# One transformer layer step for prompt and sample tokens, with final norm

A Trainium2 kernel in Tile, and a series of changes to it. Each change is traced through the code, then its result is given.

The kernel keeps 320 token columns on chip and streams the weight blocks of the projections from HBM, the first six through `raw0` and the rest through `wraw`, into `wsplit`, where the scalar and vector engines split them into a high and a low F32R part. `block` sums three matmuls per chunk of 128 features in one of three `acc` banks, and `tick` releases attention and spatial-gating steps after each group of up to eight chunks. Attention heads, gating units, the merge of both branches and a feed-forward part in three slices lead to the residual tiles `hs`. The final norm sums squares over partitions with matmuls, forms the inverse root, multiplies `hs` by it in `times` and sends the product out in `store`. Tracked reads and writes of each tile give the semaphore waits between engines, and `keep` holds the closing instructions in the printed order.

## The inputs

The reference program's inputs, by name, type and shape:

~~~text
x_prompt: float32 [1, 256, 2048]
x_sample: float32 [1, 64, 2048]
cache_k: float32 [1, 1, 256, 8, 128]
cache_v: float32 [1, 1, 256, 8, 128]
norm_mix: float32 [1, 2048]
w_in: float32 [1, 2048, 9216]
b_gate: float32 [1, 4096]
sgu_norm: float32 [1, 1024]
w_spatial: float32 [1, 8, 128, 128]
b_spatial: float32 [1, 8, 128]
w_branch_a: float32 [1, 1024, 2048]
w_branch_b: float32 [1, 1024, 2048]
w_out: float32 [1, 2048, 2048]
norm_ffn: float32 [1, 2048]
w_gate_up: float32 [1, 2048, 11264]
w_down: float32 [1, 5632, 2048]
norm_final: float32 [2048]
~~~

## The kernel

This version passes the check below.

~~~python
from contextlib import ExitStack
import concourse.bass as bass
import concourse.tile as tile
from concourse import mybir
from concourse.masks import make_identity
from concourse._compat import with_exitstack
F32 = mybir.dt.float32
F32R = mybir.dt.float32r
AF = mybir.ActivationFunctionType
ALU = mybir.AluOpType
P = 128
TP = 256
TS = 64
T = TP + TS
D = 2048
KD = D // P
H = 8
HALF = 8
FF = 5632
KF = FF // P
SLICES = ((0, 16), (16, 16), (32, 12))
PAST = 256
EPS = 1e-6
NEG = -1.0e30
QSCALE = 128.0 ** -0.5
WARM = 10
START_BUFS = 8
@with_exitstack
def stream_step(ctx: ExitStack, tc: tile.TileContext, xT, w_in, w_a, w_b, w_out, w_gu, w_down,
                gains, ws_t, bs, ck_t, cv, y_t, k_t, v_t, sv_t):
    nc = tc.nc
    pool = lambda name, bufs=1, **kw: ctx.enter_context(tc.tile_pool(name=name, bufs=bufs, **kw))
    const = pool("const")
    wraw = pool("wraw", 3)
    wsplit = pool("wsplit", 4)
    big = pool("big")
    tmp = pool("tmp", 2)
    psum = pool("psum", space=bass.MemoryType.PSUM)
    def acc():
        return psum.tile([P, 512], F32, tag="acc", bufs=3, name="acc")
    def aux():
        return psum.tile([P, 512], F32, tag="aux", bufs=4, name="aux")
    def aux1():
        return psum.tile([P, 512], F32, tag="aux1", bufs=1, name="aux1")
    state = {"tick": 0}
    later: dict[int, list] = {}
    def at(tick, fn, *a):
        assert tick > state["tick"], (tick, state["tick"])
        later.setdefault(tick, []).append((fn, a))
    def tick():
        state["tick"] += 1
        for fn, a in later.pop(state["tick"], ()):
            fn(*a)
    def weights(src, n, view=lambda t: t):
        raw = wraw.tile([P, HALF * P], F32, tag="raw", name="raw")
        d = nc.sync.dma_start(out=view(raw[:, : n * P]), in_=src)
        if state["tick"] < 4:
            tc.keep_in_program_order(d)
        wh = wsplit.tile([P, HALF * P], F32R, tag="wh", name="wh")
        wl = wsplit.tile([P, HALF * P], F32R, tag="wl", name="wl")
        nc.scalar.copy(out=wh[:, : n * P], in_=raw[:, : n * P])
        nc.vector.tensor_tensor(out=wl[:, : n * P], in0=raw[:, : n * P],
                                in1=wh[:, : n * P].bitcast(F32), op=ALU.subtract)
        return wh, wl
    def product(ps, w, j, x, first, last):
        wh, wl = w
        a, b = wh[:, j * P : (j + 1) * P], wl[:, j * P : (j + 1) * P]
        nc.tensor.matmul(ps[:, :T], a, x[0], start=first, stop=False, skip_group_check=True)
        nc.tensor.matmul(ps[:, :T], a, x[1], start=False, stop=False, skip_group_check=True)
        nc.tensor.matmul(ps[:, :T], b, x[0], start=False, stop=last, skip_group_check=True)
    def block(src, act, on=None):
        ps = acc()
        nk = len(act)
        if on is not None:
            nc.scalar.copy(out=ps[:, :T], in_=on)
        for k0 in range(0, nk, HALF):
            n = min(HALF, nk - k0)
            w = weights(src[:, k0 * P : (k0 + n) * P], n)
            for j in range(n):
                product(ps, w, j, act[k0 + j], on is None and k0 + j == 0, k0 + j == nk - 1)
            tick()
        return ps[:, :T]
    def slot(tag):
        return big.tile([P, T], F32R, tag=tag, bufs=32, name=tag)
    def pair(name):
        return big.tile([P, 2 * T], F32, tag="D", bufs=8, name=name)
    def halves(n, name):
        out, both = [], []
        for i in range(n):
            if i % 2 == 0:
                t = pair(name)
                both.append(t)
            out.append(t[:, i % 2 * T : (i % 2 + 1) * T])
        return out, both
    def split(tag, src):
        hi, lo = slot(tag), slot(tag)
        nc.scalar.copy(out=hi, in_=src)
        nc.vector.tensor_tensor(out=lo, in0=src, in1=hi.bitcast(F32), op=ALU.subtract)
        return hi, lo
    def gained(tag, src, gain):
        hi, lo = slot(tag), slot(tag)
        nc.scalar.activation(out=hi, in_=src, func=AF.Copy, scale=gain)
        nc.vector.scalar_tensor_tensor(out=lo, in0=src, scalar=gain, in1=hi.bitcast(F32),
                                       op0=ALU.mult, op1=ALU.subtract)
        return hi, lo
    def t320(tag, bufs=2, dt=F32):
        return tmp.tile([P, T], dt, tag=tag, bufs=bufs, name=tag)
    const.tile([P, 48], F32, name="margin")
    gain = const.tile([P, 88], F32, name="gain")
    nc.scalar.dma_start(out=gain, in_=gains)
    g_mix, g_ffn, g_fin = gain[:, 0:16], gain[:, 16:32], gain[:, 32:48]
    g_sgu, b_gate = gain[:, 48:56], gain[:, 56:88]
    eps_t = const.tile([P, 1], F32, name="eps_t")
    nc.gpsimd.memset(eps_t, EPS)
    mhalf = const.tile([P, T // 32], F32, name="mhalf")
    nc.gpsimd.memset(mhalf, -0.5)
    warm = const.tile([P, 1], F32, name="warm")
    nc.scalar.activation(out=warm, in_=eps_t, func=AF.Square)
    share = const.tile([P, 1], F32, name="share")
    nc.gpsimd.memset(share, 1.0 / D)
    ident = const.tile([P, P], F32, name="ident")
    make_identity(nc, ident)
    class Norm:
        def __init__(self, name, total, width):
            self.name, self.width = name, width
            self.total, self.part, self.turned = total, t320("ev"), t320("bb")
        def fold(self, n):
            src = self.total if n == 64 else self.part
            dst = self.part if n == 64 else self.turned
            nc.scalar.copy(out=dst[0:n], in_=src[n : 2 * n])
            return lambda: nc.vector.tensor_tensor(out=dst[0:n], in0=src[0:n], in1=dst[0:n], op=ALU.add)
        def root(self):
            c = t320("ev")
            nc.vector.transpose(out=c[0:32], in_=self.turned[0:32])
            ms, col = (const.tile([P, T // 32], F32, tag=t, name=t) for t in ("ms", "root"))
            nc.vector.tensor_reduce(out=ms[0:32], in_=c[0:32].rearrange("t (b p) -> t b p", p=32),
                                    axis=mybir.AxisListType.X, op=ALU.add)
            nc.vector.tensor_scalar(out=ms[0:32], in0=ms[0:32], scalar1=1.0 / self.width, scalar2=EPS,
                                    op0=ALU.mult, op1=ALU.add)
            nc.gpsimd.tensor_tensor(out=col[0:32], in0=ms[0:32], in1=mhalf[0:32], op=ALU.pow)
            self.col = col
        def spread(self):
            for q in range(32, P, 32):
                tc.keep_in_program_order(nc.scalar.copy(out=self.col[q : q + 32], in_=self.col[0:32]))
            r = const.tile([P, T], F32, tag="rms", bufs=2, name=self.name)
            tc.keep_in_program_order(nc.vector.transpose(
                out=r, in_=self.col.unsqueeze(2).broadcast_to([P, T // 32, 32])))
            return r
    def norm(name, total, width):
        r = Norm(name, total, width)
        r.fold(64)()
        r.fold(32)()
        r.root()
        return r
    class Squares:
        def __init__(self, name):
            self.total = const.tile([P, T], F32, tag="total", bufs=2, name=name)
            self.n = 0
        def add(self, src, engine=None):
            if self.n == 0:
                nc.scalar.activation(out=self.total, in_=src, func=AF.Square)
            else:
                sq = t320("sq", 1)
                nc.scalar.activation(out=sq, in_=src, func=AF.Square)
                (engine or nc.gpsimd).tensor_tensor(out=self.total, in0=self.total, in1=sq, op=ALU.add)
            self.n += 1
    w_qkv = w_in[0 : 3 * H].rearrange("(b h) p k -> b p h k", h=H)
    xs = []
    first = [[acc(), acc()], [aux(), aux()], [aux(), aux()]]
    totx = const.tile([P, T], F32, tag="total", bufs=2, name="totx")
    xp = [pair("x") for _ in range(KD // 2)]
    dummy = aux1()
    unit = nc.const_aps.tensor(1.0, [P, P], F32)
    for _ in range(WARM):
        nc.tensor.matmul(dummy[:, :P], unit, unit, start=True, stop=True)
    def load_x(c, n):
        nc.sync.dma_start(out=xp[c // 2].rearrange("p (c t) -> p c t", c=2)[:, c % 2 : c % 2 + n, :],
                          in_=xT[:, c : c + n, :])
    def load_w(b, c, n):
        raw = spool.tile([P, HALF * P], F32, tag="raw0", bufs=START_BUFS, name="raw0")
        nc.sync.dma_start(out=raw[:, : 2 * n * P].rearrange("p (h k) -> p h k", h=2),
                          in_=w_qkv[b, :, 0:2, c * P : (c + n) * P])
        return raw
    def split_w(raw, n, chunks=None):
        w = ws[-1] if chunks and chunks.start else tuple(
            wsplit.tile([P, HALF * P], F32R, tag=t, name=t) for t in ("wh", "wl"))
        r, h, l = (t[:, : 2 * n * P].rearrange("p (h k) -> p h k", h=2) for t in (raw, *w))
        if chunks:
            r, h, l = (t[:, :, chunks.start * P : chunks.stop * P] for t in (r, h, l))
        nc.scalar.copy(out=h, in_=r)
        nc.vector.tensor_tensor(out=l, in0=r, in1=h.bitcast(F32), op=ALU.subtract)
        return w
    def use_w(b, wh, wl, c, n):
        for w, parts, last in ((wh, (0, 1), False), (wl, (0,), True)):
            for j in range(n):
                for h in range(2):
                    for i in parts:
                        nc.tensor.matmul(first[b][h][:, :T], w[:, (h * n + j) * P : (h * n + j + 1) * P],
                                         xs[c + j][i], start=not last and c + j + i == 0,
                                         stop=last and c + j == KD - 1)
    def x_split(c, n):
        for m in range(c, c + n):
            xs.append(gained("A", xp[m // 2][:, m % 2 * T : (m % 2 + 1) * T], g_mix[:, m : m + 1]))
    def squares(c, n):
        for x in xp[c // 2 : (c + n) // 2]:
            if x is xp[0]:
                nc.scalar.activation(out=sqx, in_=x, func=AF.Square)
            else:
                s = spool.tile([P, 2 * T], F32, tag="xx", bufs=1, name="xx")
                nc.scalar.activation(out=s, in_=x, func=AF.Square)
                nc.vector.tensor_tensor(out=sqx, in0=sqx, in1=s, op=ALU.add)
    ENGINES = {mybir.EngineType.SP, mybir.EngineType.Activation, mybir.EngineType.DVE, mybir.EngineType.PE}
    got = {}
    STEPS = ((0, 2), (2, 2), (4, 4), (8, 4), (12, 4))
    with tc.tile_pool(name="start", bufs=1) as spool, tc.manual_schedule(engines=ENGINES):
        sqx = spool.tile([P, 2 * T], F32, name="sqx")
        load_x(0, 2)
        raws = {(0, 0): load_w(0, 0, 2)}
        for b, c in ((1, 0), (2, 0)):
            raws[b, c] = load_w(b, c, 2)
        for i, (c, n) in enumerate(STEPS[1:], 1):
            for m in range(c, c + n, 2):
                load_x(m, 2)
            if c == 8:
                load_x(12, 2)
                load_x(14, 2)
            for b in range(3):
                raws[b, c] = load_w(b, c, n)
            if c == 8:
                break
        for b in range(3):
            raws[b, 12] = load_w(b, 12, 4)
        for c, n in STEPS:
            ws = []
            if c == 0:
                x_split(0, 1)
                ws.append(split_w(raws[0, 0], n, slice(0, 1)))
                x_split(1, 1)
                split_w(raws[0, 0], n, slice(1, 2))
            else:
                x_split(c, n)
                ws.append(split_w(raws[0, c], n))
            if c == 12:
                squares(12, 4)
                nc.vector.tensor_tensor(out=totx, in0=sqx[:, :T], in1=sqx[:, T:], op=ALU.add)
                rx = Norm("rx", totx, D)
            for b, k in ((1, 64), (2, 32)):
                add = rx.fold(k) if c == 12 else lambda: None
                ws.append(split_w(raws[b, c], n))
                add()
            for b in range(3):
                use_w(b, *ws[b], c, n)
            if c in (2, 4, 8):
                squares(0 if c == 2 else c, 4)
            if c == 12:
                rx.root()
    attn = {}
    att_ctx = ExitStack()
    apool = att_ctx.enter_context(tc.tile_pool(name="attn", bufs=1))
    wst = apool.tile([P, H, P], F32, name="wst")
    bsb = apool.tile([P, H, P], F32, name="bsb")
    wso = apool.tile([P, H // 2, P], F32, name="wso")
    nc.gpsimd.memset(wso, 0.0)
    def gate_load():
        tc.keep_in_program_order(nc.sync.dma_start(out=wst.rearrange("p g t -> p (g t)"), in_=ws_t))
        nc.gpsimd.memset(wst[64:128, :, 0:64], 0.0)
        by_pair = ws_t.rearrange("p (g j t) -> j p g t", j=2, t=P)
        for j in range(2):
            r = slice(j * TS, (j + 1) * TS)
            nc.gpsimd.dma_start(out=wso[r, :, r], in_=by_pair[j, 0:TS, :, 0:TS])
    def bias_load():
        tc.keep_in_program_order(
            nc.gpsimd.dma_start(out=bsb.rearrange("p g t -> p (g t)"), in_=bs.to_broadcast([P, H * P])))
    Z, KT = 384, T + PAST
    mdiag = apool.tile([P, P], F32, name="mdiag")
    nc.gpsimd.memset(mdiag, 0.0)
    nc.gpsimd.affine_select(out=mdiag, in_=mdiag, pattern=[[-1, P]], base=0, channel_multiplier=1,
                            compare_op=ALU.is_gt, fill=NEG)
    mown = apool.tile([P, TS], F32, name="mown")
    wown = apool.tile([P, P], F32, name="wown")
    nc.gpsimd.memset(wown, 0.0)
    ROWS = (slice(0, TS), slice(TS, P))
    for r in ROWS:
        nc.gpsimd.tensor_copy(mown[r, :], mdiag[r, r])
    def att_new(p):
        attn[p] = {"q": apool.tile([P, 2, T], F32, tag="q", bufs=2, name="q"),
                   "k": apool.tile([P, 2, KT], F32, tag="k", bufs=2, name="k"),
                   "v": apool.tile([P, 2, T], F32, tag="v", bufs=2, name="v")}
    U16 = mybir.dt.uint16
    def planes(name, n):
        return pair(name)[:, 0:n].bitcast(U16).rearrange("p (w n) -> p w n", w=2)
    def apart(to, src):
        nc.scalar.copy(out=to, in_=src.bitcast(U16).rearrange("p (n w) -> p w n", w=2))
    def turn(src):
        to = planes("turned", src.shape[2])
        flat = lambda t: t.rearrange("p w n -> p (w n)")
        tc.keep_in_program_order(nc.sync.dma_start(
            out=flat(to).rearrange("p (b r) -> p b r", r=P), in_=flat(src), transpose=True))
        return to
    def together(to, src):
        nc.vector.tensor_copy(to.bitcast(U16).rearrange("p (n w) -> p w n", w=2), src)
    def att_keys(p):
        d = (nc.sync if p else nc.gpsimd).dma_start(
            out=attn[p]["k"][:, :, T:KT],
            in_=ck_t[:, 2 * p * PAST : (2 * p + 2) * PAST].rearrange("p (h t) -> p h t", h=2))
        if p:
            tc.keep_in_program_order(d)
    def att_rows(p):
        cvt = attn[p]["cv"] = apool.tile([P, 2, 2, P], F32, tag="cv", name="cv")
        tc.keep_in_program_order(nc.sync.dma_start(out=cvt.rearrange("p i h d -> p i (h d)"),
                                                   in_=cv[:, :, 2 * p * P : (2 * p + 2) * P]))
    def parts(src, engine=None):
        n = src.free_size()
        hi, lo = (slot("B")[:, 0:n] for _ in range(2))
        view = lambda t: t.rearrange("p (j d) -> p j d", j=src.shape[1]) if len(src.shape) == 3 else t
        nc.scalar.copy(out=view(hi), in_=src)
        (engine or nc.vector).tensor_tensor(out=view(lo), in0=src, in1=view(hi.bitcast(F32)), op=ALU.subtract)
        return hi, lo
    THREE = ((0, 0), (0, 1), (1, 0))
    def att_parts(p):
        s = attn[p]
        s["qp"] = parts(s["q"][:, :, P:TP])
        s["kp"] = [parts(s["k"][:, j, 0:TP]) for j in range(2)]
        own = s["qs"] = slot("B")[:, 0 : 4 * TS].rearrange("p (j w t) -> p j w t", j=2, w=2)
        new = s["q"][:, :, TP:T]
        nc.scalar.copy(out=own[:, :, 0], in_=new)
        nc.vector.tensor_tensor(out=own[:, :, 1], in0=new, in1=own[:, :, 0].bitcast(F32), op=ALU.subtract)
    def att_past(p):
        s = attn[p]
        s["ks"] = [parts(s["k"][:, j, TP:KT], nc.gpsimd if p or j == 0 else nc.vector) for j in range(2)]
    def att_scores(p):
        s = attn[p]
        q, k, qp = s["q"], s["k"], s["qp"]
        za, zs = (aux(), aux()), (aux(), aux())
        for j in range(2):
            nc.tensor.matmul(za[j][:, 0:P], q[:, j, 0:P], k[:, j, 0:P], start=True, stop=True)
            for a, b in THREE:
                nc.tensor.matmul(za[j][:, P:Z], qp[a][:, j * P : (j + 1) * P], s["kp"][j][b], start=a + b == 0, stop=a == 1)
        for j in range(2):
            for b in range(2):
                nc.tensor.matmul(zs[j][:, 0 : KT - TP], s["qs"][:, j].rearrange("p w t -> p (w t)"), s["ks"][j][b],
                                 start=b == 0, stop=b == 1)
        z = s["z"] = pair("z0"), pair("z1")[:, 0 : Z + TS]
        for j in range(2):
            diag = [t[:, 0:Z].rearrange("p (i t) -> p i t", i=3)[:, 0:3:2, :] for t in (z[j], za[j])]
            nc.vector.tensor_tensor(out=diag[0], in0=diag[1], in1=mdiag.unsqueeze(1).broadcast_to([P, 2, P]), op=ALU.add)
            nc.vector.tensor_copy(z[j][:, P : 2 * P], za[j][:, P : 2 * P])
        low = t320("mg", 1)
        for j, r in enumerate(ROWS):
            nc.scalar.copy(out=low[r, :], in_=zs[j][ROWS[1 - j], 0:T])
        for j, r in enumerate(ROWS):
            nc.vector.tensor_tensor(out=z[0][r, Z:], in0=zs[j][r, TS : TS + PAST], in1=low[r, TS:], op=ALU.add)
            nc.vector.tensor_tensor(out=z[1][r, Z:], in0=zs[j][r, 0:TS], in1=low[r, 0:TS], op=ALU.add)
        nc.vector.tensor_tensor(out=z[1][:, Z:], in0=z[1][:, Z:], in1=mown, op=ALU.add)
        if p == 0:
            tc.keep_in_program_order(nc.scalar.preload_act_table_set("natural_log_exp_and_others"))
        es = []
        for zz in z:
            e = pair("e")[:, : zz.shape[1]]
            nc.scalar.activation(out=e, in_=zz, func=AF.Abs)
            nc.scalar.activation(out=e, in_=e, func=AF.Exp, scale=-1.0)
            nc.scalar.activation(out=e, in_=e, func=AF.Ln, bias=1.0)
            nc.vector.scalar_tensor_tensor(out=e, in0=zz, scalar=0.0, in1=e, op0=ALU.max, op1=ALU.add)
            es.append(e)
        for j, lo, hi, begin in ((0, 0, P, 0.0), (0, P, Z, 0.0), (1, 0, P, 0.0), (1, P, Z, 0.0),
                                 (1, Z, Z + TS, 0.0), (0, Z, Z + PAST, es[1][:, Z : Z + 1])):
            back = es[j][:, lo:hi][:, ::-1]
            nc.vector.tensor_tensor_scan(out=back, data0=unit[:, 0:1].broadcast_to([P, hi - lo]), data1=back,
                                         initial=begin, op0=ALU.mult, op1=ALU.add)
        for zz, e in zip(z, es):
            nc.vector.tensor_tensor(out=zz, in0=zz, in1=e, op=ALU.subtract)
        nc.scalar.activation(out=z[0], in_=z[0], func=AF.Exp)
        nc.scalar.activation(out=z[1][:, 0:Z], in_=z[1][:, 0:Z], func=AF.Exp)
        for r in ROWS:
            nc.scalar.activation(out=wown[r, r], in_=z[1][r, Z:], func=AF.Exp)
        y = s["wp"] = planes("wp0", 5 * P), planes("wp1", 4 * P)
        apart(y[0], z[0])
        apart(y[1][:, :, 0:Z], z[1][:, 0:Z])
        apart(y[1][:, :, Z:], wown)
    def att_turn(p, what):
        s = attn[p]
        s[what] = [turn(t) for t in ((s["vp"],) if what == "vt" else s["wp"])]
    def att_join(p, what):
        s = attn[p]
        t = s[what]
        if what == "vt":
            av = s["av"] = apool.tile([P, 5 * P], F32, tag="av", name="av")
            together(av, t[0])
            s["ap"] = parts(av[:, 0 : 4 * P].rearrange("p (j d) -> p j d", j=2)[:, :, 0:P])
        else:
            wt = s["wt"] = apool.tile([P, 9 * P], F32, tag="wt", name="wt")
            together(wt[:, 0 : 5 * P], t[0])
            together(wt[:, 5 * P :], t[1])
            s["tp"] = [parts(wt[:, j * 5 * P : j * 5 * P + TP]) for j in range(2)]
    def att_out(p):
        s = attn.pop(p)
        wt, av, cvt = s["wt"], s["av"], s["cv"]
        po = aux1(), aux()
        mm = lambda out, a, b, first, last: nc.tensor.matmul(out, a, b, start=first, stop=last, skip_group_check=True)
        mm(po[0][:, TP : TP + P], av[:, 4 * P :], wt[:, 8 * P :], True, False)
        for j, r in enumerate(ROWS):
            for i in range(2):
                lo = Z + i * P + j * TS
                mm(po[0][:, TP + j * TS : TP + (j + 1) * TS], cvt[:, i, j, :], wt[:, lo : lo + TS], False, i == 1)
        for j in range(2):
            w = wt[:, j * 5 * P : j * 5 * P + Z]
            for a, b in THREE:
                mm(po[j][:, 0:TP], s["ap"][a][:, j * P : (j + 1) * P], s["tp"][j][b], a + b == 0, False)
            mm(po[j][:, P:TP], av[:, (2 * j + 1) * P : (2 * j + 2) * P], w[:, TP:], False, True)
        aT[2 * p] = split("B", po[0][:, 0:T])
        hi, lo = aT[2 * p + 1] = slot("B"), slot("B")
        for r, src in ((slice(0, TP), po[1][:, 0:TP]), (slice(TP, T), po[0][:, T : T + TS])):
            nc.scalar.copy(out=hi[:, r], in_=src)
            nc.vector.tensor_tensor(out=lo[:, r], in0=src, in1=hi[:, r].bitcast(F32), op=ALU.subtract)
    aT: dict[int, tuple] = {}
    def head_out(name, ps, h):
        s = attn[h // 2]
        o = s[name][:, h % 2, 0:T]
        if name == "q":
            nc.vector.scalar_tensor_tensor(out=o, in0=ps, scalar=QSCALE, in1=got["rx"],
                                           op0=ALU.mult, op1=ALU.mult)
        else:
            nc.vector.tensor_tensor(out=o, in0=ps, in1=got["rx"], op=ALU.mult)
            nc.gpsimd.dma_start(out=(k_t if name == "k" else v_t)[h], in_=o)
        if name == "v":
            j = h % 2
            if j == 0:
                s["vp"] = planes("vp", 5 * P)
            apart(s["vp"][:, :, j * TP : (j + 1) * TP], o[:, 0:TP])
            apart(s["vp"][:, :, 4 * P + j * TS : 4 * P + (j + 1) * TS], o[:, TP:T])
    def first_out():
        got["rx"] = rx.spread()
        for name, b in (("q", 0), ("k", 1), ("v", 2)):
            for h in range(2):
                head_out(name, first[b][h][:, :T], h)
    def attend(p, now):
        at(now + 2, att_scores, p)
        at(now + 5, att_turn, p, "vt")
        at(now + 11, att_rows, p)
        at(now + 8, att_join, p, "vt")
        at(now + 12, att_turn, p, "wt")
        at(now + 14, att_join, p, "wt")
        at(now + 16, att_out, p)
    att_new(0)
    at(state["tick"] + 1, first_out)
    at(state["tick"] + 2, att_parts, 0)
    at(state["tick"] + 2, att_keys, 0)
    at(state["tick"] + 3, att_past, 0)
    attend(0, state["tick"] + 2)
    at(state["tick"] + 14, gate_load)
    at(state["tick"] + 16, bias_load)
    for h in range(2, H):
        if h % 2 == 0:
            att_new(h // 2)
            at(state["tick"] + 6, att_keys, h // 2)
            at(state["tick"] + 9, att_past, h // 2)
        for name, b in (("k", 1), ("q", 0), ("v", 2)):
            head_out(name, block(w_in[b * H + h], xs), h)
        if h % 2:
            att_parts(h // 2)
            attend(h // 2, state["tick"])
    sq = Squares("sq_v")
    vs, _ = halves(H, "vs")
    for g in range(H):
        ps = block(w_in[4 * H + g], xs)
        t = t320("ev")
        nc.vector.tensor_tensor(out=t, in0=ps, in1=got["rx"], op=ALU.mult)
        nc.scalar.activation(out=vs[g], in_=t, func=AF.Gelu_apprx_tanh)
        sq.add(vs[g])
    nv = norm("rv", sq.total, H * P)
    us, _ = halves(H, "us")
    bT: dict[int, tuple] = {}
    vplane, vturned, vnat = {}, {}, {}
    def sgu_norm():
        got["rv"] = nv.spread()
    def sgu_gain(p):
        own = apool.tile([P, 2, T], F32, tag="q", bufs=2, name="vown")[:, 0, 0:P]
        for j in range(2):
            g = 2 * p + j
            for out, r in ((vs[g][:, 0:TP], slice(0, TP)), (own[:, j * TS : (j + 1) * TS], slice(TP, T))):
                nc.vector.scalar_tensor_tensor(out=out, in0=vs[g][:, r], scalar=g_sgu[:, g : g + 1],
                                               in1=got["rv"][:, r], op0=ALU.mult, op1=ALU.mult)
            nc.gpsimd.dma_start(out=sv_t[g], in_=own[:, j * TS : (j + 1) * TS])
        y = vplane[p] = planes("vsp", 5 * P)
        for j in range(2):
            apart(y[:, :, j * TP : (j + 1) * TP], vs[2 * p + j][:, 0:TP])
        apart(y[:, :, 4 * P :], own)
    def sgu_turn(p):
        vturned[p] = turn(vplane.pop(p))
    def sgu_join(p):
        t = apool.tile([P, 5 * P], F32, tag="av", name="vsn") if p % 2 else apool.tile([P, 9 * P], F32, tag="wt", name="vsn")
        together(t[:, 0 : 5 * P], vturned.pop(p))
        vnat[p] = t[:, 0 : 5 * P].rearrange("p (i d) -> p i d", i=5)
    def sgu_mix(p):
        vn = vnat.pop(p)
        pg = [aux(), aux()]
        nc.tensor.matmul(pg[0][:, 256:384], vn[:, 4], wso[:, p], start=True, stop=True)
        for i in range(4):
            nc.tensor.matmul(pg[i // 2][:, i % 2 * P : (i % 2 + 1) * P], vn[:, i], wst[:, 2 * p + i // 2, :],
                             start=True, stop=True)
        for j in range(2):
            g = 2 * p + j
            b = t320("bb")
            nc.vector.tensor_tensor(out=b[:, 0:TP].rearrange("p (i t) -> p i t", i=2),
                                    in0=pg[j][:, 0:TP].rearrange("p (i t) -> p i t", i=2),
                                    in1=bsb[:, g : g + 1, :].broadcast_to([P, 2, P]), op=ALU.add)
            nc.vector.tensor_tensor(out=b[:, TP:T], in0=pg[0][:, TP + j * TS : TP + (j + 1) * TS],
                                    in1=bsb[:, g, 0:TS], op=ALU.add)
            nc.vector.tensor_tensor(out=b, in0=b, in1=us[g], op=ALU.mult)
            bT[g] = split("B", b)
    base = state["tick"]
    at(base + 1, sgu_norm)
    for p, mix in enumerate((9, 11, 14, 18)):
        at(base + 1 + 3 * p, sgu_gain, p)
        at(base + 6 + 3 * p, sgu_turn, p)
        at(base + (8, 10, 13, 16)[p], sgu_join, p)
        at(base + mix, sgu_mix, p)
    for g in range(H):
        ps = block(w_in[3 * H + g], xs)
        t = t320("ev")
        nc.vector.tensor_tensor(out=t, in0=ps, in1=got["rx"], op=ALU.mult)
        nc.scalar.activation(out=us[g], in_=t, func=AF.Gelu_apprx_tanh)
    mctx = ExitStack()
    merged = []
    for m in range(KD):
        gate = []
        for i in range(2):
            ps = block(w_in[5 * H + i * KD + m], xs)
            t = t320("ev")
            nc.vector.tensor_tensor(out=t, in0=ps, in1=got["rx"], op=ALU.mult)
            gt = t320(f"gate{i}", 1)
            nc.scalar.activation(out=gt, in_=t, func=AF.Sigmoid, bias=b_gate[:, i * KD + m : i * KD + m + 1])
            gate.append(gt)
        if m == 0:
            att_ctx.close()
            mpool = mctx.enter_context(tc.tile_pool(name="merged", bufs=1))
        ps = block(w_a[m], [aT[h] for h in range(H)])
        t = t320("mg", 1)
        nc.vector.tensor_tensor(out=t, in0=ps, in1=gate[0], op=ALU.mult)
        ps = block(w_b[m], [bT[g] for g in range(H)])
        nc.vector.tensor_tensor(out=gate[1], in0=ps, in1=gate[1], op=ALU.mult)
        nc.vector.tensor_tensor(out=t, in0=t, in1=gate[1], op=ALU.add)
        hi = mpool.tile([P, T], F32R, tag="C", bufs=32, name="mh")
        lo = mpool.tile([P, T], F32R, tag="C", bufs=32, name="ml")
        nc.scalar.copy(out=hi, in_=t)
        nc.vector.tensor_tensor(out=lo, in0=t, in1=hi.bitcast(F32), op=ALU.subtract)
        merged.append((hi, lo))
    (hs, ypair), hg = halves(KD, "h"), []
    sq = Squares("sq_h")
    for m in range(KD):
        x = t320("xr")
        tc.keep_in_program_order(nc.sync.dma_start(out=x, in_=xT[:, m, :]))
        ps = block(w_out[m], merged)
        nc.vector.tensor_tensor(out=hs[m], in0=ps, in1=x, op=ALU.add)
        hg.append(gained("A", hs[m], g_ffn[:, m : m + 1]))
        sq.add(hs[m], nc.vector if m == KD - 1 else None)
    mctx.close()
    nh = norm("rh", sq.total, D)
    at(state["tick"] + 2, lambda: got.update(rh=nh.spread()))
    sqf = Squares("sq_f")
    last = const.tile([P, T], F32, name="last")
    PIECES = (slice(0, P), slice(P, T))
    keep = tc.keep_in_program_order
    for s0, n in SLICES:
        act = []
        pend = []
        def finish(pg, pu):
            t = t320("ev")
            nc.vector.tensor_tensor(out=t, in0=pg, in1=got["rh"], op=ALU.mult)
            nc.scalar.activation(out=t, in_=t, func=AF.Silu)
            u = t320("bb")
            nc.vector.tensor_tensor(out=u, in0=pu, in1=got["rh"], op=ALU.mult)
            nc.vector.tensor_tensor(out=u, in0=u, in1=t, op=ALU.mult)
            act.append(split("B", u))
        for j in range(s0, s0 + n):
            pg = block(w_gu[j], hg)
            pu = block(w_gu[KF + j], hg)
            finish(pg, pu)
        if s0 + n == KF:
            cols = aux()
            keep(nc.vector.memset(cols[0:64, 0:2], 0.0))
            keep(nc.vector.memset(cols[64:128, 0:1], 0.0))
            keep(nc.vector.memset(cols[64:128, 1:2], 1.0))
            keep(nc.scalar.preload_act_table_set("sqrt_and_others"))
        for m in range(KD):
            end = s0 + n == KF and m == KD - 1
            ps = block(w_down[m][:, s0 * P : (s0 + n) * P], act, hs[m] if end else None)
            if end:
                for r in PIECES:
                    keep(nc.scalar.activation(out=last[:, r], in_=ps[:, r], func=AF.Square))
            else:
                nc.vector.tensor_tensor(out=hs[m], in0=ps, in1=hs[m], op=ALU.add)
            if s0 + n < KF:
                continue
            if m < KD - 1:
                sqf.add(hs[m], nc.vector)
                if m == 0:
                    nc.vector.tensor_scalar(out=sqf.total, in0=sqf.total, scalar1=EPS * D / P, scalar2=None, op0=ALU.add)
                keep(nc.vector.tensor_scalar(out=hs[m], in0=hs[m], scalar1=g_fin[:, m : m + 1], scalar2=None,
                                             op0=ALU.mult))
    inner, outer = PIECES
    COLS = (inner, slice(P, TP), slice(TP, T))
    own, near_p, far = aux1(), aux(), aux()
    mean, root = (const.tile([P, 3], F32, name=t) for t in ("mean", "root3"))
    near = const.tile([P, T], F32, tag="rms", bufs=2, name="near")
    def column(t, c):
        r = COLS[c]
        out = cols[0 : r.stop - r.start, c - 1 : c] if c else own[:, 0:1]
        keep(nc.tensor.matmul(out, t[:, r], share, start=c == 0 and t is not last, stop=t is last,
                              skip_group_check=True))
    def factor(c, n):
        keep(nc.vector.reciprocal(mean[:, c : c + n], cols[:, 0:2] if c else own[:, 0:1]))
        keep(nc.scalar.activation(out=root[:, c : c + n], in_=mean[:, c : c + n], func=AF.Sqrt))
    def spread(c):
        r = COLS[c]
        keep(nc.tensor.matmul((far if c else near_p)[:, r], root[:, c : c + 1].to_broadcast([P, P]),
                              ident[:, 0 : r.stop - r.start], start=c < 2, stop=c != 1, skip_group_check=True))
    column(sqf.total, 0)
    column(sqf.total, 1)
    column(last, 0)
    factor(0, 1)
    column(sqf.total, 2)
    column(last, 1)
    column(last, 2)
    spread(0)
    factor(1, 2)
    keep(nc.tensor.matmul(acc()[:, :P], unit, unit, start=True, stop=True))
    spread(1)
    spread(2)
    keep(nc.scalar.copy(out=near[:, inner], in_=near_p[:, inner]))
    keep(nc.scalar.activation(out=hs[KD - 1], in_=ps, func=AF.Copy, scale=g_fin[:, KD - 1 : KD]))
    queues = [nc.sync, nc.scalar]
    def times(c, n, t, engine):
        y = ypair[c // 2].rearrange("p (c t) -> p c t", c=2)[:, c % 2 : c % 2 + n, t]
        f = (far if t is outer else near if engine is nc.gpsimd else near_p)[:, t].unsqueeze(1).broadcast_to([P, n, t.stop - t.start])
        keep(engine.tensor_tensor(out=y, in0=y, in1=f, op=ALU.mult))
    def store(c, n, t):
        y = ypair[c // 2].rearrange("p (c t) -> p c t", c=2)[:, c % 2 : c % 2 + n, t]
        keep(queues[0].dma_start(out=y_t[:, c : c + n, t], in_=y))
        queues.reverse()
    EARLY, POOLED = 4, 10
    for c, n in ((0, 1), (1, 1), (2, 2)):
        times(c, n, inner, nc.vector)
        store(c, n, inner)
    for c in range(EARLY, POOLED, 2):
        times(c, 2, inner, nc.gpsimd)
    for c, n in ((0, 1), (1, 1), (2, 2)):
        times(c, n, outer, nc.vector)
        store(c, n, outer)
    for c in range(EARLY, KD, 2):
        if c >= POOLED:
            times(c, 2, inner, nc.vector)
        times(c, 2, outer, nc.vector)
        store(c, 2, slice(0, T))
def _blocks(w):
    k, c = w.shape
    return w.reshape(k // P, P, c // P, P).transpose(2, 1, 0, 3).reshape(c // P, P, k)
def _columns(v):
    return v.reshape(-1, P).T
def kernel(**inputs):
    import numpy as np
    import concourse.bacc as bacc
    from concourse.bass_utils import run_bass_kernel_spmd
    a = {k: np.asarray(v) for k, v in inputs.items()}
    x = np.concatenate([a["x_prompt"][0], a["x_sample"][0]], axis=0)
    arrays = {
        "xT": x.T.reshape(KD, P, T).transpose(1, 0, 2),
        "w_in": _blocks(a["w_in"][0]),
        "w_a": _blocks(a["w_branch_a"][0]),
        "w_b": _blocks(a["w_branch_b"][0]),
        "w_out": _blocks(a["w_out"][0]),
        "w_gu": _blocks(a["w_gate_up"][0]),
        "w_down": _blocks(a["w_down"][0]),
        "gains": np.concatenate([_columns(a[n].reshape(-1)) for n in
                                 ("norm_mix", "norm_ffn", "norm_final", "sgu_norm", "b_gate")], axis=1),
        "ws_t": a["w_spatial"][0].transpose(2, 0, 1).reshape(P, H * P),
        "bs": a["b_spatial"][0].reshape(1, H * P),
        "ck_t": a["cache_k"][0, 0].transpose(2, 1, 0).reshape(P, H * PAST),
        "cv": a["cache_v"][0, 0].reshape(2, P, H * P).transpose(1, 0, 2),
    }
    arrays = {n: np.ascontiguousarray(v) for n, v in arrays.items()}
    outs = {"y_t": (P, KD, T), "k_t": (H, P, T), "v_t": (H, P, T), "sv_t": (H, P, TS)}
    nc = bacc.Bacc("TRN2", target_bir_lowering=False, num_devices=1)
    args = [nc.dram_tensor(n, v.shape, F32, kind="ExternalInput").ap() for n, v in arrays.items()]
    args += [nc.dram_tensor(n, s, F32, kind="ExternalOutput").ap() for n, s in outs.items()]
    with tile.TileContext(nc) as tc:
        stream_step(tc, *args)
    r = run_bass_kernel_spmd(nc, [arrays], core_ids=[0]).results[0]
    def rows(t):
        return np.ascontiguousarray(t.transpose(2, 0, 1))
    y, k, v, sv = rows(r["y_t"].transpose(1, 0, 2)), rows(r["k_t"]), rows(r["v_t"]), rows(r["sv_t"])
    return (
        y[:TP].reshape(1, TP, D), y[TP:].reshape(1, TS, D),
        k[:TP].reshape(1, 1, TP, H, P), v[:TP].reshape(1, 1, TP, H, P),
        k[TP:].reshape(1, 1, TS, H, P), v[TP:].reshape(1, 1, TS, H, P),
        sv.reshape(1, 1, TS, H * P),
    )
~~~

## The check

Each version is built for the chip and then run in the instruction-level simulator with its race detector on. The run must end, and the outputs must be finite and agree with the reference within bounds. A version can fail by a data race (a PSUM bank conflict among them), a semaphore race, a deadlock, NaN or inf, wrong values, a read of memory that it has not written, or a refusal by the build. The simulator fills memory that was never written with NaN and refuses most reads of bytes that still belong to an earlier tile. Tile gives a tile its slot at its first write; tiles of one tag take their slots in the order in which the code first writes them, while other ready work may be reordered; a deadlock over slots is found when the kernel is built.

## Change 1, to the kernel above

~~~diff
--- before.py
+++ after.py
@@ -106,6 +106,8 @@
     def t320(tag, bufs=2, dt=F32):
         return tmp.tile([P, T], dt, tag=tag, bufs=bufs, name=tag)
     const.tile([P, 48], F32, name="margin")
+    mones = const.tile([P, P], F32, name="mones")
+    tc.keep_in_program_order(nc.gpsimd.memset(mones, -1.0))
     gain = const.tile([P, 88], F32, name="gain")
     nc.scalar.dma_start(out=gain, in_=gains)
     g_mix, g_ffn, g_fin = gain[:, 0:16], gain[:, 16:32], gain[:, 32:48]
@@ -116,8 +118,8 @@
     nc.gpsimd.memset(mhalf, -0.5)
     warm = const.tile([P, 1], F32, name="warm")
     nc.scalar.activation(out=warm, in_=eps_t, func=AF.Square)
-    share = const.tile([P, 1], F32, name="share")
-    nc.gpsimd.memset(share, 1.0 / D)
+    tiny = const.tile([P, 1], F32, name="tiny")
+    nc.gpsimd.memset(tiny, 1e-20)
     ident = const.tile([P, P], F32, name="ident")
     make_identity(nc, ident)
     class Norm:
@@ -577,17 +579,15 @@
             pu = block(w_gu[KF + j], hg)
             finish(pg, pu)
         if s0 + n == KF:
-            cols = aux()
-            keep(nc.vector.memset(cols[0:64, 0:2], 0.0))
-            keep(nc.vector.memset(cols[64:128, 0:1], 0.0))
-            keep(nc.vector.memset(cols[64:128, 1:2], 1.0))
-            keep(nc.scalar.preload_act_table_set("sqrt_and_others"))
+            keep(nc.scalar.preload_act_table_set("abs_reciprocal_sqrt_and_small"))
         for m in range(KD):
             end = s0 + n == KF and m == KD - 1
             ps = block(w_down[m][:, s0 * P : (s0 + n) * P], act, hs[m] if end else None)
             if end:
                 for r in PIECES:
                     keep(nc.scalar.activation(out=last[:, r], in_=ps[:, r], func=AF.Square))
+                keep(nc.vector.tensor_scalar(out=hs[m], in0=ps, scalar1=g_fin[:, m : m + 1], scalar2=None,
+                                             op0=ALU.mult))
             else:
                 nc.vector.tensor_tensor(out=hs[m], in0=ps, in1=hs[m], op=ALU.add)
             if s0 + n < KF:
@@ -599,40 +599,34 @@
                 keep(nc.vector.tensor_scalar(out=hs[m], in0=hs[m], scalar1=g_fin[:, m : m + 1], scalar2=None,
                                              op0=ALU.mult))
     inner, outer = PIECES
-    COLS = (inner, slice(P, TP), slice(TP, T))
-    own, near_p, far = aux1(), aux(), aux()
-    mean, root = (const.tile([P, 3], F32, name=t) for t in ("mean", "root3"))
-    near = const.tile([P, T], F32, tag="rms", bufs=2, name="near")
-    def column(t, c):
-        r = COLS[c]
-        out = cols[0 : r.stop - r.start, c - 1 : c] if c else own[:, 0:1]
-        keep(nc.tensor.matmul(out, t[:, r], share, start=c == 0 and t is not last, stop=t is last,
-                              skip_group_check=True))
-    def factor(c, n):
-        keep(nc.vector.reciprocal(mean[:, c : c + n], cols[:, 0:2] if c else own[:, 0:1]))
-        keep(nc.scalar.activation(out=root[:, c : c + n], in_=mean[:, c : c + n], func=AF.Sqrt))
-    def spread(c):
-        r = COLS[c]
-        keep(nc.tensor.matmul((far if c else near_p)[:, r], root[:, c : c + 1].to_broadcast([P, P]),
-                              ident[:, 0 : r.stop - r.start], start=c < 2, stop=c != 1, skip_group_check=True))
-    column(sqf.total, 0)
-    column(sqf.total, 1)
-    column(last, 0)
-    factor(0, 1)
-    column(sqf.total, 2)
-    column(last, 1)
-    column(last, 2)
-    spread(0)
-    factor(1, 2)
-    keep(nc.tensor.matmul(acc()[:, :P], unit, unit, start=True, stop=True))
-    spread(1)
-    spread(2)
-    keep(nc.scalar.copy(out=near[:, inner], in_=near_p[:, inner]))
-    keep(nc.scalar.activation(out=hs[KD - 1], in_=ps, func=AF.Copy, scale=g_fin[:, KD - 1 : KD]))
+    COLS = (slice(P, TP), slice(TP, T))
+    ps, cols = aux1(), aux()
+    keep(nc.tensor.matmul(cols[:, 1:2], mones, tiny, start=True, stop=False, skip_group_check=True))
+    for i, t in enumerate((sqf.total, last)):
+        keep(nc.tensor.matmul(ps[:, inner], mones, t[:, inner], start=i == 0, stop=i == 1))
+        for c, r in enumerate(COLS):
+            keep(nc.tensor.matmul(cols[0 : r.stop - r.start, c : c + 1], t[:, r], mones[:, 0:1], start=False,
+                                  stop=i == 1, skip_group_check=True))
+    near, root, half = const.tile([P, T], F32, tag="rms", bufs=2, name="near"), t320("ev"), t320("bb")
+    ms, col = (const.tile([P, 2], F32, name=t) for t in ("mean", "power"))
+    x, e = root[:, inner], half[:, inner]
+    keep(nc.scalar.activation(out=x, in_=ps[:, inner], func=AF.Abs_reciprocal_sqrt, scale=-1.0 / D))
+    keep(nc.scalar.activation(out=e, in_=x, func=AF.Square, scale=(0.5 / D) ** 0.5))
+    keep(nc.vector.tensor_scalar(out=ms[:, 0:2], in0=cols[:, 0:2], scalar1=-1.0 / D, scalar2=None, op0=ALU.mult))
+    keep(nc.gpsimd.tensor_tensor(out=col[:, 0:2], in0=ms[:, 0:2], in1=mhalf[:, 0:2], op=ALU.pow))
+    keep(nc.vector.tensor_tensor(out=e, in0=e, in1=ps[:, inner], op=ALU.mult))
+    keep(nc.vector.scalar_tensor_tensor(out=near[:, inner], in0=e, scalar=1.5, in1=x, op0=ALU.add, op1=ALU.mult))
+    far = aux()
+    awake = acc()
+    for _ in range(4):
+        keep(nc.tensor.matmul(awake[:, :P], unit, unit, start=True, stop=True))
+    for c, r in enumerate(COLS):
+        keep(nc.tensor.matmul(far[:, r], col[:, c : c + 1].to_broadcast([P, P]), ident[:, 0 : r.stop - r.start],
+                              start=c == 0, stop=c == 1, skip_group_check=True))
     queues = [nc.sync, nc.scalar]
     def times(c, n, t, engine):
         y = ypair[c // 2].rearrange("p (c t) -> p c t", c=2)[:, c % 2 : c % 2 + n, t]
-        f = (far if t is outer else near if engine is nc.gpsimd else near_p)[:, t].unsqueeze(1).broadcast_to([P, n, t.stop - t.start])
+        f = (near if t is inner else far)[:, t].unsqueeze(1).broadcast_to([P, n, t.stop - t.start])
         keep(engine.tensor_tensor(out=y, in0=y, in1=f, op=ALU.mult))
     def store(c, n, t):
         y = ypair[c // 2].rearrange("p (c t) -> p c t", c=2)[:, c % 2 : c % 2 + n, t]
@@ -642,6 +636,7 @@
     for c, n in ((0, 1), (1, 1), (2, 2)):
         times(c, n, inner, nc.vector)
         store(c, n, inner)
+    keep(nc.gpsimd.tensor_copy(col[:, 0:1], hs[EARLY - 1][:, 0:1]))
     for c in range(EARLY, POOLED, 2):
         times(c, 2, inner, nc.gpsimd)
     for c, n in ((0, 1), (1, 1), (2, 2)):
~~~

The change replaces the end of the final norm: matmuls with `mones` sum the squares, `Abs_reciprocal_sqrt` plus a correction step builds `near`, a Pool power builds `col`, and `hs[KD - 1]` is scaled inside the `w_down` loop. Two things are to be checked: whether the `tiny` matmul leaves both columns of `cols` fit for the `start=False` matmuls, and whether `col` is overwritten only after the `far` matmuls read it.

`nc.tensor.matmul(cols[:, 1:2], mones, tiny, start=True` sums 128 products of -1.0 and 1e-20, so column 1 holds -1.28e-18 in all 128 rows. By the Trainium skill's page "PSUM — Partial Sum Buffer", such a start clears the written-bits of the bank in the quadrants written, and a matmul without it overwrites where the bit is clear and adds where it is set. Column 0 is clear: its matmul over `sqf.total` overwrites, and the one over `last` adds. In column 1, rows 0 to 63 add both sums to the seed, and rows 64 to 127 keep it. Times -1/2048 it is 6.25e-22, whose power of -0.5 is 4e10. That is finite and meets only zeros of `ident[:, 0:64]`.

Both `far` matmuls read `col` and are written before `keep(nc.gpsimd.tensor_copy(col[:, 0:1], hs[EARLY - 1][:, 0:1]))`. The copy writes bytes that the first of them reads. A write after a read of one tile is tracked across engines, so the Pool engine waits for that matmul's completion. The later `times` calls read `near` and `far`, which the copy leaves alone.

Verdict: it passes the check.

Result: the version passed the check.

## Change 2, on top of change 1

~~~diff
--- before.py
+++ after.py
@@ -586,8 +586,6 @@
             if end:
                 for r in PIECES:
                     keep(nc.scalar.activation(out=last[:, r], in_=ps[:, r], func=AF.Square))
-                keep(nc.vector.tensor_scalar(out=hs[m], in0=ps, scalar1=g_fin[:, m : m + 1], scalar2=None,
-                                             op0=ALU.mult))
             else:
                 nc.vector.tensor_tensor(out=hs[m], in0=ps, in1=hs[m], op=ALU.add)
             if s0 + n < KF:
~~~

The change deletes the vector instruction that wrote `ps`, scaled by a column of `g_fin`, into `hs[m]` on the last `w_down` block. Two things are to be checked: whether `last` is complete before the closing matmuls read it, and whether `hs[KD - 1]` holds the finished sum scaled by `g_fin` when `times` reads it.

With `end` true, `for r in PIECES` squares `ps[:, r]` into `last[:, r]` for columns 0 to 127 and 128 to 319, which is all 320. `block` had copied `hs[m]` into `ps` and added the twelve chunks of the slice, so `last` holds squares of the finished sum. The closing matmuls read `last` after those two writes and wait for them through the tracked dependency. This place holds.

`hs[KD - 1]` is `hs[15]`. In slice `(32, 12)`, `m` = 15 makes `end` true, so the `else` branch with `in1=hs[m], op=ALU.add` is passed over. The test `if m < KD - 1:` also passes over the multiplication by `g_fin[:, m : m + 1]`. `hs[15]` therefore still holds the residual with slices `(0, 16)` and `(16, 16)` only: twelve chunks are missing and the gain is not applied.

The `times` calls with `c` = 14 cover `hs[14]` and `hs[15]`, multiply the stale half by the norm factor, and `store` sends it to `y_t`. Features 1920 to 2047 come out wrong for prompt and sample rows alike.

Verdict: it gives wrong values.

Result: the version gave wrong values.

~~~text
output 0 (1, 256, 2048): relative error 1.877e-01 (under 2e-2 is asked for); farthest at (0, 249, 1970): 2.9184916019439697 for 12.300612449645996
output 1 (1, 64, 2048): relative error 1.829e-01 (under 2e-2 is asked for); farthest at (0, 8, 2003): 2.4901187419891357 for 11.029417037963867
output 2 (1, 1, 256, 8, 128): relative error 4.507e-07 (under 2e-2 is asked for); farthest at (0, 0, 85, 7, 83): -6.277702331542969 for -6.277710437774658
output 3 (1, 1, 256, 8, 128): relative error 4.494e-07 (under 2e-2 is asked for); farthest at (0, 0, 174, 6, 1): -6.906280517578125 for -6.90626859664917
output 4 (1, 1, 64, 8, 128): relative error 4.495e-07 (under 2e-2 is asked for); farthest at (0, 0, 14, 4, 84): -8.399879455566406 for -8.399888038635254
[cut]
~~~

## Change 3, on top of change 1

~~~diff
--- before.py
+++ after.py
@@ -118,8 +118,8 @@
     nc.gpsimd.memset(mhalf, -0.5)
     warm = const.tile([P, 1], F32, name="warm")
     nc.scalar.activation(out=warm, in_=eps_t, func=AF.Square)
-    tiny = const.tile([P, 1], F32, name="tiny")
-    nc.gpsimd.memset(tiny, 1e-20)
+    share = const.tile([P, 1], F32, name="share")
+    nc.gpsimd.memset(share, 1.0 / D)
     ident = const.tile([P, P], F32, name="ident")
     make_identity(nc, ident)
     class Norm:
@@ -579,6 +579,10 @@
             pu = block(w_gu[KF + j], hg)
             finish(pg, pu)
         if s0 + n == KF:
+            ps_end, cols = aux1(), aux()
+            keep(nc.vector.memset(cols[0:64, 0:2], 0.0))
+            keep(nc.vector.memset(cols[64:128, 0:1], 0.0))
+            keep(nc.vector.memset(cols[64:128, 1:2], 1.0))
             keep(nc.scalar.preload_act_table_set("abs_reciprocal_sqrt_and_small"))
         for m in range(KD):
             end = s0 + n == KF and m == KD - 1
@@ -600,21 +604,19 @@
                                              op0=ALU.mult))
     inner, outer = PIECES
     COLS = (slice(P, TP), slice(TP, T))
-    ps, cols = aux1(), aux()
-    keep(nc.tensor.matmul(cols[:, 1:2], mones, tiny, start=True, stop=False, skip_group_check=True))
     for i, t in enumerate((sqf.total, last)):
-        keep(nc.tensor.matmul(ps[:, inner], mones, t[:, inner], start=i == 0, stop=i == 1))
+        keep(nc.tensor.matmul(ps_end[:, inner], mones, t[:, inner], start=i == 0, stop=i == 1))
         for c, r in enumerate(COLS):
-            keep(nc.tensor.matmul(cols[0 : r.stop - r.start, c : c + 1], t[:, r], mones[:, 0:1], start=False,
+            keep(nc.tensor.matmul(cols[0 : r.stop - r.start, c : c + 1], t[:, r], share, start=False,
                                   stop=i == 1, skip_group_check=True))
     near, root, half = const.tile([P, T], F32, tag="rms", bufs=2, name="near"), t320("ev"), t320("bb")
     ms, col = (const.tile([P, 2], F32, name=t) for t in ("mean", "power"))
     x, e = root[:, inner], half[:, inner]
-    keep(nc.scalar.activation(out=x, in_=ps[:, inner], func=AF.Abs_reciprocal_sqrt, scale=-1.0 / D))
+    keep(nc.scalar.activation(out=x, in_=ps_end[:, inner], func=AF.Abs_reciprocal_sqrt, scale=-1.0 / D))
     keep(nc.scalar.activation(out=e, in_=x, func=AF.Square, scale=(0.5 / D) ** 0.5))
-    keep(nc.vector.tensor_scalar(out=ms[:, 0:2], in0=cols[:, 0:2], scalar1=-1.0 / D, scalar2=None, op0=ALU.mult))
+    keep(nc.vector.tensor_copy(ms[:, 0:2], cols[:, 0:2]))
     keep(nc.gpsimd.tensor_tensor(out=col[:, 0:2], in0=ms[:, 0:2], in1=mhalf[:, 0:2], op=ALU.pow))
-    keep(nc.vector.tensor_tensor(out=e, in0=e, in1=ps[:, inner], op=ALU.mult))
+    keep(nc.vector.tensor_tensor(out=e, in0=e, in1=ps_end[:, inner], op=ALU.mult))
     keep(nc.vector.scalar_tensor_tensor(out=near[:, inner], in0=e, scalar=1.5, in1=x, op0=ALU.add, op1=ALU.mult))
     far = aux()
     awake = acc()
~~~

The change drops the `tiny` matmul, seeds `cols` by vector memsets before the last `w_down` loop, sums its columns with `share`, and renames the row-sum tile `ps_end`. Two things are to be checked: whether the `start=False` matmuls into `cols` give the right sums whatever the bank's written-bits, and whether the signs and scales reaching `ms` and `near` agree with `share` and `mones`.

The memsets put 0.0 into column 0 on all rows and into column 1 on rows 0 to 63, and 1.0 into column 1 on rows 64 to 127. Vector writes leave the written-bits as they were. The matmul over `sqf.total` either adds to 0.0 where the bit is set or overwrites 0.0 where it is clear, which gives the same sum. It sets the bit, so the matmul over `last` adds. The output `cols[0:64, 1:2]` lies in the two lower quadrants, so rows 64 to 127 keep 1.0.

`share` is 1/2048, so `cols` holds the positive mean, and `tensor_copy` hands it to `ms` unchanged. The power of -0.5 is 1.0 in the spare rows, which meet zeros of `ident[:, 0:64]`.

`mones` is -1.0, so `ps_end[:, inner]` is minus the sum, and `scale=-1.0 / D` gives a positive mean M and `x` near M to the power -0.5. The square scaled by 0.5/D, times `ps_end`, is -0.5·M·x². Adding 1.5 and multiplying by `x` is the correction step for the same inverse root.

Verdict: it passes the check.

Result: the version passed the check.

## Change 4, on top of change 3

~~~diff
--- before.py
+++ after.py
@@ -580,9 +580,7 @@
             finish(pg, pu)
         if s0 + n == KF:
             ps_end, cols = aux1(), aux()
-            keep(nc.vector.memset(cols[0:64, 0:2], 0.0))
-            keep(nc.vector.memset(cols[64:128, 0:1], 0.0))
-            keep(nc.vector.memset(cols[64:128, 1:2], 1.0))
+            keep(nc.vector.memset(cols[:, 0:2], 0.0))
             keep(nc.scalar.preload_act_table_set("abs_reciprocal_sqrt_and_small"))
         for m in range(KD):
             end = s0 + n == KF and m == KD - 1
~~~

The change replaces the three memsets of `cols`, which wrote zeros and a block of ones, by one memset of zero over both columns. Two things are to be checked: whether the `start=False` matmuls into `cols` add to a correct starting value, and whether rows 64 to 127 of `col[:, 1:2]` are finite when the `far` matmul contracts over all partitions.

`cols[:, 0:2]` is 0.0 in all 128 rows before the loop. The first `start=False` matmul into a column adds to zero where the written-bit is set and overwrites zero where it is clear. The second finds the bit set and adds. Column 0 gets its mean in 128 rows, and column 1 gets its mean in rows 0 to 63. The starting value is right for every row that is summed.

`COLS` is `(slice(P, TP), slice(TP, T))`, 128 and 64 columns wide, so the second output is `cols[0:64, 1:2]`. Its 64 rows are two quadrants, and rows 64 to 127 of column 1 keep the memset's 0.0. `tensor_copy(ms[:, 0:2], cols[:, 0:2])` carries those zeros on, and the Pool power raises them to -0.5, which is infinity in 64 rows of `col[:, 1:2]`.

The `far` matmul with `c` = 1 broadcasts that column to 128 by 128, so half of its stationary operand is infinite. Those rows meet zeros of `ident[:, 0:64]`, and infinity times zero is NaN in every sum of `far[:, 256:320]`.

Verdict: it produces NaN or inf.

Result: the version produced NaN or inf.

~~~text
NonfiniteError: power_16596 has 8192 nonfinite elements, 50%
~~~

## Change 5, to the kernel above

~~~diff
--- before.py
+++ after.py
@@ -106,6 +106,8 @@
     def t320(tag, bufs=2, dt=F32):
         return tmp.tile([P, T], dt, tag=tag, bufs=bufs, name=tag)
     const.tile([P, 48], F32, name="margin")
+    mones = const.tile([P, P], F32, name="mones")
+    tc.keep_in_program_order(nc.gpsimd.memset(mones, -1.0))
     gain = const.tile([P, 88], F32, name="gain")
     nc.scalar.dma_start(out=gain, in_=gains)
     g_mix, g_ffn, g_fin = gain[:, 0:16], gain[:, 16:32], gain[:, 32:48]
@@ -588,6 +590,8 @@
             if end:
                 for r in PIECES:
                     keep(nc.scalar.activation(out=last[:, r], in_=ps[:, r], func=AF.Square))
+                keep(nc.vector.tensor_scalar(out=hs[m], in0=ps, scalar1=g_fin[:, m : m + 1], scalar2=None,
+                                             op0=ALU.mult))
             else:
                 nc.vector.tensor_tensor(out=hs[m], in0=ps, in1=hs[m], op=ALU.add)
             if s0 + n < KF:
@@ -632,7 +636,7 @@
     queues = [nc.sync, nc.scalar]
     def times(c, n, t, engine):
         y = ypair[c // 2].rearrange("p (c t) -> p c t", c=2)[:, c % 2 : c % 2 + n, t]
-        f = (far if t is outer else near if engine is nc.gpsimd else near_p)[:, t].unsqueeze(1).broadcast_to([P, n, t.stop - t.start])
+        f = (near if t is inner else far)[:, t].unsqueeze(1).broadcast_to([P, n, t.stop - t.start])
         keep(engine.tensor_tensor(out=y, in0=y, in1=f, op=ALU.mult))
     def store(c, n, t):
         y = ypair[c // 2].rearrange("p (c t) -> p c t", c=2)[:, c % 2 : c % 2 + n, t]
~~~

The change adds a constant tile `mones`, writes `hs[m]` as `ps` scaled by `g_fin` on the last `w_down` block, and makes every inner `times` read `near`. Two things are to be checked: whether `hs[KD - 1]` carries the factor `g_fin` exactly once after both of its writes, and whether `near[:, inner]` is filled before each inner `times` reads it.

On the last block the vector engine writes `ps` times `g_fin[:, 15:16]` into `hs[15]`. Later `nc.scalar.activation(out=hs[KD - 1], in_=ps, func=AF.Copy, scale=g_fin[:, KD - 1 : KD])` writes the same bytes again. Its input is `ps`, not `hs[15]`, so the second write replaces the first and the gain enters once. The end of the kernel names its tiles `own`, `near_p` and `far`, so `ps` is still the last block's tile, and it keeps its `acc` slot until this reader is done. The matmul into `acc()` takes another of the three slots. The two writes to `hs[15]` are ordered by the tracked dependency, and the `times` calls with `c` = 14 follow both.

`spread(0)` fills `near_p[:, 0:128]`, and `nc.scalar.copy(out=near[:, inner], in_=near_p[:, inner])` copies these 128 columns to SBUF. Each inner `times` is written after that copy and reads `near`, so the vector and Pool engines both wait for the scalar engine's write. The values are the ones in `near_p`, and `near` is a `const` tile that Pool can read.

Verdict: it passes the check.

Result: the version passed the check.

## Change 6, on top of change 3

~~~diff
--- before.py
+++ after.py
@@ -610,12 +610,11 @@
             keep(nc.tensor.matmul(cols[0 : r.stop - r.start, c : c + 1], t[:, r], share, start=False,
                                   stop=i == 1, skip_group_check=True))
     near, root, half = const.tile([P, T], F32, tag="rms", bufs=2, name="near"), t320("ev"), t320("bb")
-    ms, col = (const.tile([P, 2], F32, name=t) for t in ("mean", "power"))
+    col = const.tile([P, 2], F32, name="power")
     x, e = root[:, inner], half[:, inner]
     keep(nc.scalar.activation(out=x, in_=ps_end[:, inner], func=AF.Abs_reciprocal_sqrt, scale=-1.0 / D))
     keep(nc.scalar.activation(out=e, in_=x, func=AF.Square, scale=(0.5 / D) ** 0.5))
-    keep(nc.vector.tensor_copy(ms[:, 0:2], cols[:, 0:2]))
-    keep(nc.gpsimd.tensor_tensor(out=col[:, 0:2], in0=ms[:, 0:2], in1=mhalf[:, 0:2], op=ALU.pow))
+    keep(nc.gpsimd.tensor_tensor(out=col[:, 0:2], in0=cols[:, 0:2], in1=mhalf[:, 0:2], op=ALU.pow))
     keep(nc.vector.tensor_tensor(out=e, in0=e, in1=ps_end[:, inner], op=ALU.mult))
     keep(nc.vector.scalar_tensor_tensor(out=near[:, inner], in0=e, scalar=1.5, in1=x, op0=ALU.add, op1=ALU.mult))
     far = aux()
~~~

The change removes the tile `ms` and the vector copy into it, so the Pool power instruction takes `cols[:, 0:2]` as its first input. Two things are to be checked: whether each row of `cols[:, 0:2]` holds a positive value when the power is taken, and whether every operand of that instruction lies in memory its engine can access.

Column 0 of `cols` sums squares times `share` in 128 rows, and column 1 does so in rows 0 to 63. `sqf.total` had `EPS * D / P` added in each partition, so every one of these means is above zero. Rows 64 to 127 of column 1 keep the 1.0 of the memset. All 256 bases of the power are positive, and the first place holds.

The instruction is `nc.gpsimd.tensor_tensor(out=col[:, 0:2], in0=cols[:, 0:2], in1=mhalf[:, 0:2], op=ALU.pow)`. `col` and `mhalf` come from `const`, a pool in SBUF. `cols` comes from `aux()`, which calls `psum.tile`, and that pool is opened with `space=bass.MemoryType.PSUM`. The Trainium skill's page "PSUM — Partial Sum Buffer" states that GpSimd has neither a read nor a write port to PSUM and that an operand there fails verification.

In the version it starts from, the vector engine, which can read PSUM, moved the two columns to `ms` first. Here the Pool engine is handed the PSUM tile itself as its first input, so the build refuses the instruction before anything runs.

Verdict: the build refuses it.

Result: the version was refused by the build.

~~~text
ValueError: I-16600 (InstTensorTensor): ins[0], tensor 'aux_15721', is in PSUM, which the Pool engine (nc.gpsimd) cannot read or write, and the compiler refuses it. Issue this instruction on nc.vector or nc.scalar, or give it a tensor in SBUF
  line 683, in kernel: stream_step(tc, *args)
  line 617, in stream_step: keep(nc.gpsimd.tensor_tensor(out=col[:, 0:2], in0=cols[:, 0:2], in1=mhalf[:, 0:2], op=ALU.pow))
~~~

## Change 7, to the kernel above

This one passes the check and is taken as given; a later change starts from it.

~~~diff
--- before.py
+++ after.py
@@ -577,7 +577,7 @@
             pu = block(w_gu[KF + j], hg)
             finish(pg, pu)
         if s0 + n == KF:
-            cols = aux()
+            ps_end, cols = aux1(), aux()
             keep(nc.vector.memset(cols[0:64, 0:2], 0.0))
             keep(nc.vector.memset(cols[64:128, 0:1], 0.0))
             keep(nc.vector.memset(cols[64:128, 1:2], 1.0))
~~~

## Change 8, on top of change 7

~~~diff
--- before.py
+++ after.py
@@ -578,10 +578,8 @@
             finish(pg, pu)
         if s0 + n == KF:
             ps_end, cols = aux1(), aux()
-            keep(nc.vector.memset(cols[0:64, 0:2], 0.0))
-            keep(nc.vector.memset(cols[64:128, 0:1], 0.0))
-            keep(nc.vector.memset(cols[64:128, 1:2], 1.0))
-            keep(nc.scalar.preload_act_table_set("sqrt_and_others"))
+            keep(nc.vector.memset(cols[:, 0:2], 0.0))
+            keep(nc.scalar.preload_act_table_set("abs_reciprocal_sqrt_and_small"))
         for m in range(KD):
             end = s0 + n == KF and m == KD - 1
             ps = block(w_down[m][:, s0 * P : (s0 + n) * P], act, hs[m] if end else None)
~~~

The change replaces the three memsets of `cols` by one memset of zero, and preloads `abs_reciprocal_sqrt_and_small` in place of `sqrt_and_others`. Two things are to be checked: whether the right table set is active when `factor` runs `Sqrt`, and whether rows 64 to 127 of `root[:, 2:3]` are finite when `spread(2)` contracts over all partitions.

`factor` runs `func=AF.Sqrt`, while the set named before the loop is `abs_reciprocal_sqrt_and_small`. The build places a table load before every activation that needs one, so the preload settles only what is loaded early, and `Sqrt` finds its own set. This place holds.

`COLS[2]` is `slice(TP, T)`, 64 columns wide, so `column(sqf.total, 2)` and `column(last, 2)` write `cols[0:64, 1:2]`. Their 64 rows are two quadrants, and rows 64 to 127 of column 1 keep the 0.0 of `memset(cols[:, 0:2], 0.0)`. Rows 0 to 63 start from a correct zero.

`factor(1, 2)` then runs `nc.vector.reciprocal` from `cols[:, 0:2]` into `mean[:, 1:3]`. In column 2 of `mean`, rows 64 to 127 become 1/0, which is infinity: 64 of the 256 values. The `Sqrt` reads them and leaves infinity in `root[64:128, 2:3]`. `spread(2)` multiplies those rows by the zeros of `ident[:, 0:64]`, and infinity times zero makes every sum in `far[:, 256:320]` NaN.

Verdict: it produces NaN or inf.

Result: the version produced NaN or inf.

~~~text
NonfiniteError: mean_16586 has 64 nonfinite elements, 25%
~~~

## Change 9, on top of change 1

~~~diff
--- before.py
+++ after.py
@@ -636,7 +636,6 @@
     for c, n in ((0, 1), (1, 1), (2, 2)):
         times(c, n, inner, nc.vector)
         store(c, n, inner)
-    keep(nc.gpsimd.tensor_copy(col[:, 0:1], hs[EARLY - 1][:, 0:1]))
     for c in range(EARLY, POOLED, 2):
         times(c, 2, inner, nc.gpsimd)
     for c, n in ((0, 1), (1, 1), (2, 2)):
~~~

The change deletes the Pool copy from `hs[EARLY - 1]` into `col[:, 0:1]` that stood before the Pool `times` calls. Two things are to be checked: whether `near[:, inner]` is complete before the Pool `times` calls read it, and whether each `store` from `EARLY` on waits for both the inner and the outer product of its tile.

`near[:, inner]` is written once, by the vector `scalar_tensor_tensor` that ends with `op0=ALU.add, op1=ALU.mult`. The Pool calls are `times(c, 2, inner, nc.gpsimd)` for `c` = 4, 6 and 8, and their second input is `near[:, inner]`, a `const` tile in SBUF. The read follows that write on another engine, so the tracked dependency makes Pool wait for the write's completion. `hs[4]` to `hs[9]`, the other input, were scaled by `g_fin` on the vector engine and are waited for in the same way. The deleted copy wrote `col[:, 0:1]` after the last matmul that reads `col`, so its value fed nothing.

For `c` from 4 to 14, `store(c, 2, slice(0, T))` reads all 320 columns of both halves of `ypair[c // 2]`. Columns 0 to 127 are written by Pool for `c` = 4, 6, 8 and by vector for 10, 12, 14; columns 128 to 319 are written by vector. Both writes are traced before the store and overlap its source, so the DMA waits for both. The two products touch disjoint columns, so their mutual order is free.

Verdict: it passes the check.

Result: the version passed the check.

## Change 10, on top of change 3

~~~diff
--- before.py
+++ after.py
@@ -614,8 +614,7 @@
     x, e = root[:, inner], half[:, inner]
     keep(nc.scalar.activation(out=x, in_=ps_end[:, inner], func=AF.Abs_reciprocal_sqrt, scale=-1.0 / D))
     keep(nc.scalar.activation(out=e, in_=x, func=AF.Square, scale=(0.5 / D) ** 0.5))
-    keep(nc.vector.tensor_copy(ms[:, 0:2], cols[:, 0:2]))
-    keep(nc.gpsimd.tensor_tensor(out=col[:, 0:2], in0=ms[:, 0:2], in1=mhalf[:, 0:2], op=ALU.pow))
+    keep(nc.gpsimd.tensor_tensor(out=col[:, 0:2], in0=cols[:, 0:2], in1=mhalf[:, 0:2], op=ALU.pow))
     keep(nc.vector.tensor_tensor(out=e, in0=e, in1=ps_end[:, inner], op=ALU.mult))
     keep(nc.vector.scalar_tensor_tensor(out=near[:, inner], in0=e, scalar=1.5, in1=x, op0=ALU.add, op1=ALU.mult))
     far = aux()
~~~

The change deletes the vector copy from `cols` into `ms`, leaves `ms` allocated, and gives `cols[:, 0:2]` to the Pool power instruction as its first input. Two things are to be checked: whether the Pool engine can reach every operand of that instruction, and whether the allocated tile `ms` needs no write for the build and the run to succeed.

The power instruction is issued on `nc.gpsimd` with three operands. `col` is a `const` tile and `mhalf` is a `const` tile, both in SBUF. The first input, `cols[:, 0:2]`, belongs to a tile from `aux()`, which is `psum.tile([P, 512], F32, tag="aux", ...)` in a pool opened with `space=bass.MemoryType.PSUM`. The tensor, vector and scalar engines have ports to PSUM; GpSimd has none for reading and none for writing.

In the version it starts from, `nc.vector.tensor_copy(ms[:, 0:2], cols[:, 0:2])` carried the 256 values into SBUF, and Pool read them from `ms`. Here Pool would have to fetch them from the bank that the `share` matmuls filled. The compiler's verification rejects a GpSimd operand in PSUM, so the build stops at this instruction.

`ms` is still named in `ms, col = (const.tile([P, 2], F32, name=t) for t in ("mean", "power"))`. A tile gets its slot at its first write, and it needs a written value only for a read. With its writer and its reader both gone, `ms` asks for neither, and this place is harmless.

Verdict: the build refuses it.

Result: the version was refused by the build.

~~~text
ValueError: I-16601 (InstTensorTensor): ins[0], tensor 'aux_15721', is in PSUM, which the Pool engine (nc.gpsimd) cannot read or write, and the compiler refuses it. Issue this instruction on nc.vector or nc.scalar, or give it a tensor in SBUF
  line 683, in kernel: stream_step(tc, *args)
  line 617, in stream_step: keep(nc.gpsimd.tensor_tensor(out=col[:, 0:2], in0=cols[:, 0:2], in1=mhalf[:, 0:2], op=ALU.pow))
~~~

## Change 11, to the kernel above

~~~diff
--- before.py
+++ after.py
@@ -632,7 +632,7 @@
     queues = [nc.sync, nc.scalar]
     def times(c, n, t, engine):
         y = ypair[c // 2].rearrange("p (c t) -> p c t", c=2)[:, c % 2 : c % 2 + n, t]
-        f = (far if t is outer else near if engine is nc.gpsimd else near_p)[:, t].unsqueeze(1).broadcast_to([P, n, t.stop - t.start])
+        f = (near if t is inner else far)[:, t].unsqueeze(1).broadcast_to([P, n, t.stop - t.start])
         keep(engine.tensor_tensor(out=y, in0=y, in1=f, op=ALU.mult))
     def store(c, n, t):
         y = ypair[c // 2].rearrange("p (c t) -> p c t", c=2)[:, c % 2 : c % 2 + n, t]
~~~

The change makes `times` take its inner factor from `near` on every engine, where vector calls had read `near_p`. Two things are to be checked: whether `near[:, inner]` holds the same factor as `near_p[:, inner]` before the first inner `times` reads it, and whether `far[:, outer]` is complete when the outer `times` calls read it.

`spread(0)` writes `near_p[:, 0:128]` with `start=c < 2`, so the bank's written-bits are cleared and the 128 columns are overwritten with the inner factor. `nc.scalar.copy(out=near[:, inner], in_=near_p[:, inner])` then copies those columns as F32 to F32, without scale or bias, so both tiles hold the same numbers. Every inner `times` is written after this copy. Its read of `near` follows the scalar engine's write, so the vector engine waits for that completion just as the Pool engine does. `near` lies in SBUF, which both can read.

`outer` is `slice(P, T)`, columns 128 to 319. `spread(1)` writes `far[:, 128:256]` with a start, which clears the bits of the whole bank. `spread(2)` writes `far[:, 256:320]` without one; its bits are clear, so it overwrites. The 128 and 64 columns make up all 192, each in 128 rows.

Both matmuls are written before the first outer `times`, which reads `far[:, outer]` on the vector engine. That read overlaps both outputs, so it waits for both to complete. Each such call has one PSUM input, `far`.

Verdict: it passes the check.

Result: the version passed the check.
